# A change to a kernel

A Trainium2 kernel in raw Bass. Each change is traced through the code before it is run; then its result is given, and at the end why.

## The inputs

From the reference program:

~~~python
D_MODEL = 2048
BATCH = 1
SEQ = 1024
DEPTH = 1
CHUNK = 64
D_MIX = D_MODEL
EPS = 1e-6
A_WIDTH = D_MIX // 4
A_GROUPS = 4
A_GDIM = A_WIDTH // A_GROUPS
A_BLOCK = 128
B_HEAD_DIM = 64
B_HEADS = (D_MIX // 2) // B_HEAD_DIM
B_KV_HEADS = 4
B_GQA = B_HEADS // B_KV_HEADS
B_WIDTH = B_HEADS * B_HEAD_DIM
B_KV_WIDTH = B_KV_HEADS * B_HEAD_DIM
WINDOW = 128
WIN_CHUNKS = WINDOW // CHUNK
BAND = WIN_CHUNKS * CHUNK
C_WIDTH = D_MIX - A_WIDTH - B_WIDTH
POOL_SIZES = (2, 4, 8, 16)
C_GROUPS = 4
C_GDIM = C_WIDTH // C_GROUPS
REL_BUCKETS = 32
REL_MAX_DIST = 128
IN_SIZES = (A_WIDTH, A_WIDTH, A_WIDTH,
            B_WIDTH, B_KV_WIDTH, B_KV_WIDTH, B_WIDTH,
            C_WIDTH, C_WIDTH)
D_IN = A_WIDTH * 3 + B_WIDTH * 2 + B_KV_WIDTH * 2 + C_WIDTH * 2
kernel_name = "hybrid_gmlp_swa_pool_streaming_encoder"
_drawn_inputs = setup_inputs
def setup_inputs(seed: int = 0) -> dict:
    key = jax.random.key(seed)
    ks = jax.random.split(key, 13)
    f32 = jnp.float32
    n = lambda k, shape: jax.random.normal(k, shape, dtype=f32)
    return {
        "x": n(ks[0], (BATCH, SEQ, D_MODEL)),
        "norm_g": 1.0 + 0.1 * n(ks[1], (DEPTH, D_MODEL)),
        "w_in": n(ks[2], (DEPTH, D_MODEL, D_IN)) * D_MODEL ** -0.5,
        "a_ln_g": 1.0 + 0.1 * n(ks[3], (DEPTH, A_WIDTH)),
        "a_ln_b": 0.1 * n(ks[4], (DEPTH, A_WIDTH)),
        "a_w_s": n(ks[5], (DEPTH, A_GROUPS, A_BLOCK, A_BLOCK)) * A_BLOCK ** -0.5,
        "a_b_s": 1.0 + 0.1 * n(ks[6], (DEPTH, A_GROUPS, A_BLOCK)),
        "b_sinks": n(ks[7], (DEPTH, B_HEADS)),
        "rel_bias": 0.5 * n(ks[8], (REL_BUCKETS, B_HEADS)),
        "c_w_pool": n(ks[9], (DEPTH, C_GROUPS, C_GDIM, C_GDIM)) * C_GDIM ** -0.5,
        "c_scale": 1.0 + 0.1 * n(ks[10], (DEPTH, C_WIDTH)),
        "w_out": n(ks[11], (DEPTH, D_MIX, D_MODEL)) * D_MIX ** -0.5,
        "final_g": 1.0 + 0.1 * n(ks[12], (D_MODEL,)),
    }
def setup_inputs(seed=0):
    import zlib
    import numpy as np
    out = dict(_drawn_inputs(seed))
    spreads = {}
    factors = {'a_ln_g': 3.791,
     'a_ln_b': 3.707,
     'a_b_s': 2.991,
     'b_sinks': 33.159,
     'rel_bias': 3.246,
     'c_scale': 2.752}
    for name, (base, spread) in spreads.items():
        noise = np.random.default_rng([zlib.crc32(name.encode()), seed]).standard_normal(out[name].shape)
        drawn = base * np.exp(spread * noise) if base else spread * noise
        out[name] = __import__('jax').numpy.asarray(drawn.astype(out[name].dtype))
    for name, factor in factors.items():
        out[name] = (out[name] * factor).astype(out[name].dtype)
    return out
~~~

## The kernel

This version passes the check below. Parts that the changes do not touch are left out, as marked.

~~~python
import math
from contextlib import ExitStack
import numpy as np
import concourse.bass as bass
from concourse import mybir
ALU = mybir.AluOpType
ACT = mybir.ActivationFunctionType
AX = mybir.AxisListType
F32 = mybir.dt.float32
F32R = mybir.dt.float32r
P = 128
SEQ, D = 1024, 2048
HALVES = 2
HS = SEQ // HALVES
ST = HS // P
KT = D // P
# ... lines 17 to 26 left out
PAIRS = 7
PAIR_F, PAIR_TA, PAIR_TB, PAIR_C, PAIR_A, PAIR_O = range(6)
PRODUCTS = 7
STEPS = 2 * PRODUCTS
CHUNKS = PAIRS * STEPS
TOTAL = CHUNKS
# ... lines 33 to 57 stand in the diff
        for r in range(3):
# ... lines 59 to 66 stand in the diff
        if k == q:
            return n + ADDS[p][q] * (st + 1)
        n += ST * ADDS[p][k]
def first_copies(p, st):
    return ST * sum(1 for b in range(p) if early(b) and b < PAIR_O) + st + 1
def p1_copies(p, st):
    return ST * sum(1 if early(b) else 2 for b in range(p)) + (1 if early(p) else 2) * (st + 1)
def u_copies(p, st):
    return ST * sum(1 for b in range(p) if early(b)) + st + 1
PIECES = 32
PIECE_AT = tuple(step(PAIR_TA, 8) + m for m in range(16)) + tuple(step(PAIR_TB, 11) + m for m in range(16))
PIECE_OF = {t: m for m, t in enumerate(PIECE_AT)}
def piece(m):
# ... lines 80 to 95 stand in the diff
AT_NORM = ((15, 16), (19, 19))
AT_SGU = ((17, 18), (19, 20))
# ... lines 98 to 113 left out
def stage_table():
    stored, table, items, sums = [0] * STAGES, {}, 0, 0
    for t, kind, i, pairs in JOBS:
        before = tuple(stored)
# ... lines 118 to 135 left out
def wait_chain(eng, bank_done, group_done, n, st):
    if st == ST - 1:
        eng.wait_ge(group_done, 2 * n + 2)
    else:
        eng.wait_ge(bank_done[st], n + 1)
def tile_heads(i):
    return 8 * (i // 4) + i % 4, 8 * (i // 4) + 4 + i % 4
def build(nc, x, x_t, w_b, norm_g, ln_g, ln_b, w_s, b_s, sinks, rel_bias, one_hot, inv_count, w_pool,
# ... lines 144 to 150 left out
    with ExitStack() as ctx:
# ... lines 152 to 166 left out
        def sem(name):
            return ctx.enter_context(nc.semaphore(name))
# ... lines 169 to 203 left out
        at_stage = at[0]
# ... lines 205 to 210 left out
        def quad(name, offset):
            return place(name, [P, 4, HS], offset=offset)
        at_a = (at_op + 12 * kb, at_op + 28 * kb, at_x1, at_x1 + 4 * kb)
        at_b = (at_raw, at_raw + 4 * kb, at_va, at_ln)
        y11 = [quad("kv11", at_b[0]), quad("ta11", at_a[0]), quad("tb11", at_b[0]), quad("tc11", at_a[3]), quad("tg11", at_b[2]),
               quad("o11", at_a[1]), quad("u11", at_b[0])]
        y12 = [quad("va12", at_b[1]), quad("ta12", at_a[1]), quad("tb12", at_b[1]), quad("tc12", at_a[1]), quad("tg12", at_k),
               quad("o12", at_a[0]), quad("u12", at_b[1])]
        y21 = [quad("kv21", at_b[2]), quad("ta21", at_a[2]), quad("tb21", at_b[2]), quad("tc21", at_a[2]), quad("tg21", at_v),
               quad("o21", at_a[3]), quad("u21", at_b[2])]
        y22 = [quad("va22", at_stage), quad("ta22", at_a[3]), quad("tb22", at_b[3]), quad("tc22", at_a[0]), quad("tg22", at_bias),
               quad("o22", at_a[2]), quad("u22", at_b[3])]
        x_quads = {"a11": [quad(f"xa{h}", at_x1 + 4 * h * kb) for h in range(2)],
                   "a12": [quad(f"xb{h}", at_a[h]) for h in range(2)],
                   "a21": [quad("xc0", at_ln), quad("xc1", at_k + 8 * kb)],
# ... lines 226 to 233 stand in the diff
        va = (y12[PAIR_F], y22[PAIR_F])
        stage_c = place("stage_c", [P, 4, HS], F32R, offset=at_b[3])
# ... lines 236 to 254 left out
        minus_g_sb = sb("minus_g_sb", [P, KT])
# ... lines 256 to 262 left out
        ones = sb("ones", [P, P])
# ... lines 264 to 284 left out
        GATES = ((step(PAIR_TA, 10), y12[PAIR_TA], rstd_row[0], ACT.Silu), (step(PAIR_TA, 12), y22[PAIR_TA], rstd_row[1], ACT.Silu),
# ... lines 286 to 288 left out
                 (step(PAIR_A, 12), a_out[1], rstd_row[1], ACT.Gelu), (step(PAIR_O, 0), y21[PAIR_A], rstd_row[1], ACT.Silu))
        GATE_FROM = ((PAIR_TA, Q_S4), (PAIR_TA, Q_S3), (PAIR_TB, Q_A12), (PAIR_TB, Q_A22), (PAIR_C, Q_A12), (PAIR_C, Q_A22),
                     (PAIR_A, Q_A11), (PAIR_A, Q_S4), (PAIR_A, Q_S3), (PAIR_A, Q_A22))
# ... lines 292 to 301 stand in the diff
            j = 2 * (r % 2)
            return first[:, j, :], first[:, j + 1, :], second[:, j, :], second[:, j + 1, :]
# ... lines 304 to 311 left out
        N = [psum(f"n_bank{i}") for i in range(4)]
        e_banks = ctx.enter_context(nc.psum_tensor("e_bank", [P, 2, 512], F32))
        E = [e_banks[:, i, :] for i in range(2)]
        PT_bank, O_bank = T[0], T[1]
        SGU_BANKS = ((E[0], E[1], E[0], E[1]), (T[0], T[1], E[0], E[1]))
        act_warm = sem("act_warm")
# ... lines 318 to 325 stand in the diff
        a22_scaled, s3_made, s2_made, s1_made, s4_made = (sem("a22_scaled"), sem("s3_made"), sem("s2_made"),
                                                          sem("s1_made"), sem("s4_made"))
        rows_loaded, rows_squared = [sem(f"rows_loaded{i}") for i in range(2)], sem("rows_squared")
        ln_loaded = sem("ln_loaded")
        consts_loaded, consts_set = sem("consts_loaded"), sem("consts_set")
# ... lines 331 to 345 left out
        sums_made, s_hi_done, s_lo_done = sem("sums_made"), sem("s_hi_done"), sem("s_lo_done")
        stored = [sem(f"stored{i}") for i in range(STAGES)]
# ... lines 348 to 354 stand in the diff
        pool_in, pool_ready, c_done, a_done = sem("pool_in"), sem("pool_ready"), sem("c_done"), sem("a_done")
        first_res_loaded, res_loaded, res_added = sem("first_res_loaded"), sem("res_loaded"), sem("res_added")
# ... lines 357 to 364 left out
        def wait_weights(eng, J, part):
# ... lines 366 to 371 left out
            else:
                role = ROLE[p][j // 2]
                eng.wait_ge(w_loaded[BUFS[p][role]][j % 2], loaded(p, role, RAW_LOAD[p][j // 2]))
        def wait_stored(eng, kind, i, after=True, pairs=range(STAGES)):
# ... lines 376 to 385 left out
        def _(sp):
            def load_first(n, part):
# ... lines 388 to 397 stand in the diff
                for k in range(4):
                    q, i, hi, lo = first_slot(n, k)
                    sp.wait_ge(f_lo_done, first_index(n, k))
                    sp.dma_start(x_parts[q, i].rearrange("p h s -> p (h s)"),
# ... lines 402 to 410 stand in the diff
            def rows(a, n):
                return bass.AP(a.tensor, 0, [[0, P], [1, n]])
# ... lines 413 to 442 left out
            def save_job(kind, i):
# ... lines 444 to 460 left out
                else:
                    a11, a12 = sum_tiles(i)[0:2]
# ... lines 463 to 469 left out
            def load_s(n):
                p, j = divmod(n, STEPS)
                q = ORDERS[p][j // 2]
                parts = x_parts if p < PAIR_O else m_parts
                if n == STEPS * PAIR_O:
                    wait_stored(sp, "m", 7)
                if n == STEPS * PAIR_O + 1:
                    wait_stored(sp, "m", 13)
                if n == STEPS * PAIR_O + 3:
                    wait_stored(sp, "m", 15)
                if n == STEPS * PAIR_O + 4:
                    wait_stored(sp, "t", 3)
                if n == STEPS * PAIR_O + 5:
                    wait_stored(sp, "t", 7)
                for k in range(4):
                    b = 4 * n + k
                    if k < 3:
                        sp.wait_ge(s_free, 3 * (n - 2) + k + 1)
                    else:
                        sp.wait_ge(group_done, n - 2 + 1)
                    if n < STEPS + 2:
                        sp.wait_ge(f_saved[b % S_SLOTS], 16 * PRODUCTS)
                    sp.dma_start(s_ring[:, b % S_SLOTS, :, :].bitcast(F32).rearrange("p h s -> p (h s)"),
                                 parts[q, 4 * (j % 2) + k].rearrange("p h s -> p (h s)")
                                 ).then_inc(s_loaded[b % S_SLOTS], 16)
            def load_w(buf, p, block_of, c):
                sp.dma_start(Wb[buf][c][:], w_b[p, block_of, c]).then_inc(w_loaded[buf][c], 16)
            def split_done(n):
                sp.wait_ge(lo_done, split_index(n, split_parts(n) - 1) + 1)
            def sums_done(p, count):
                sp.wait_ge(w_summed, 8 * p + count)
            def pair_loads(n):
                p, j = divmod(n, STEPS)
# ... lines 503 to 509 stand in the diff
                        if j == 6 + c:
                            split_done(n)
                            load_w(third, p, B12, c)
# ... lines 513 to 558 left out
            def result_loads(n):
# ... lines 560 to 571 left out
                if n == STEPS * PAIR_A + 13:
                    sp.wait_ge(a_done, 1)
                    sp.dma_start(y11[PAIR_O][:], x_rows(0, 0)).then_inc(first_res_loaded, 16)
# ... lines 575 to 577 left out
                if n == STEPS * PAIR_O + 8:
                    sp.dma_start(y11[PAIR_O + 1][:], x_rows(0, 2)).then_inc(first_res_loaded, 16)
                if p >= PAIR_O:
                    i = 3 * (p - PAIR_O)
                    for k, (at_step, m, c) in enumerate(((6, 0, 1), (9, 1, 1), (12, 1, 0))):
                        if j == at_step:
                            if i + k > 0:
                                sp.wait_ge(res_added, i + k)
# ... lines 586 to 620 stand in the diff
                    load_bias(0)
                for t in ROWS_LOADED.get(n, ()):
                    load_rows(t)
                for half in range(HALVES):
                    if n == AT_TURN[half] + 2:
# ... lines 626 to 628 left out
                if J == PIECE_AT[15] + 1:
# ... lines 630 to 636 stand in the diff
                    for c, y, done, count in ((0, y11[PAIR_O], y_scaled, 4), (1, y12[PAIR_O], y_scaled, 8),
                                              (2, y11[PAIR_O + 1], y_normed, 4), (3, y12[PAIR_O + 1], y_normed, 8)):
# ... lines 639 to 671 left out
        def _(sc):
# ... lines 673 to 704 left out
            def second_scale(y, st, count):
                sc.wait_ge(y_inverted, count)
                sc.wait_ge(y_weighed, 4)
                sc.activation(y[:, st, :], y[:, st, :], ACT.Copy, scale=rstd_y[1][:, st:st + 1]).then_inc(y_scaled, 1)
            def split_hi(J, parts=(0, 1)):
                for part in parts:
                    wait_weights(sc, J, part)
                    if J >= 2:
                        sc.wait_ge(group_done, J - 1)
                    width = GW // split_parts(J)
                    part = slice(width * part, width * part + width)
                    sc.activation(w_hi[:, J % 2, part], w_source(J)[:, part], ACT.Copy).then_inc(hi_done, 1)
            def first_hi(n, k):
# ... lines 718 to 726 stand in the diff
                    sc.wait_ge(s1_made, i + 1)
                elif q == Q_S4:
                    sc.wait_ge(s4_made, i + 1)
                elif q == Q_S3:
                    sc.wait_ge(s3_made, i + 1)
                else:
                    sc.wait_ge(a22_scaled, i + 1)
                if n >= 2:
                    if k < 3:
                        sc.wait_ge(s_free, 3 * (n - 2) + k + 1)
                    else:
                        sc.wait_ge(group_done, n - 2 + 1)
                    sc.wait_ge(f_saved[i], 16 * (n // 2))
                if scale is None:
                    sc.activation(hi, src[:], ACT.Copy).then_inc(f_hi_done, 1)
                else:
                    sc.activation(hi, src[:], ACT.Copy, scale=scale).then_inc(f_hi_done, 1)
            def scale_a22(r):
                sc.wait_ge(a22_loaded[r // 4], 16)
                sc.activation(a22[r][:], a22[r][:], ACT.Copy, scale=gain(Q_A22, r)).then_inc(a22_scaled, 1)
# ... lines 747 to 750 left out
            def row_roots(half):
                sc.wait_ge(consts_set, 3)
# ... lines 753 to 755 left out
            def copy_rows(half):
                sc.wait_ge(rows_made, half + 1)
                sc.activation(rstd_row[half][:], E[1], ACT.Copy).then_inc(rows_copied, 1)
            def keys_values(half):
                sc.wait_ge(rstd_done, half + 1)
                sc.wait_ge(f_lo_done, 4 * STEPS)
# ... lines 762 to 768 stand in the diff
                    sc.activation(v2[:, st, :], y[:, 3 * P:4 * P], ACT.Copy, scale=scale).then_inc(v_evac, 1)
            def keys_hi(half):
                for pair, dst in ((0, k_hi[:, CHUNK + HS * half:CHUNK + HS * half + HS]), (1, k2_hi[:])):
# ... lines 772 to 774 left out
                    sc.activation(dst, T[pair][:], ACT.Copy).then_inc(k_hi_done, 1)
# ... lines 776 to 782 stand in the diff
                sc.wait_ge(ln_var, half + 1)
                sc.activation(root_ln[:], mean_var[:, :, 1], ACT.Sqrt, bias=eps_sb[:]).then_inc(ln_root, 1)
            def split_item(slot, src):
                sc.activation(slot, src, ACT.Copy).then_inc(s_hi_done, 1)
            def job(kind, i):
# ... lines 788 to 821 left out
                else:
                    a11, a12 = sum_tiles(i)[0:2]
# ... lines 824 to 827 left out
            def copy_first(p, sts):
# ... lines 829 to 832 left out
                for st in sts:
                    wait_chain(sc, bank_done, group_done, PRODUCTS * p + ORDERS[p].index(Q_A12), st)
                    sc.activation(y11[p][:, st, :], N[st][:], ACT.Copy).then_inc(first_copied, 1)
            def copy_p1(p, sts):
# ... lines 837 to 844 left out
                for st in sts:
                    wait_chain(sc, bank_done, group_done, PRODUCTS * p + ORDERS[p].index(Q_A11), st)
# ... lines 847 to 857 stand in the diff
                elif p == PAIR_O:
# ... lines 859 to 861 left out
                for st in sts:
                    sc.wait_ge(y_added, added(p, Q_S2, st))
                    sc.activation(y21[p][:, st, :], y12[p][:, st, :], ACT.Copy).then_inc(u_copied, 1)
            def copies_of(J, before):
                pp, jj = divmod(J - 1 if before else J, STEPS)
                sts = (ST - 1,) if before else range(ST - 1)
                if jj % 2 == 1:
                    q = ORDERS[pp][jj // 2]
                    if q == Q_A12 and early(pp) and pp < PAIR_O:
# ... lines 871 to 877 stand in the diff
                sc.activation(tile[:], tile[:], fn).then_inc(y_gated, 1)
            def query_hi(m):
                blk, half, i, tp = piece(m)
                p, q = q_from[blk][half]
                sc.wait_ge(y_added, added(p, q, i % 4))
# ... lines 883 to 886 left out
                sc.activation(q_hi[:], q_tiles[blk][half][:, i % 4, :], ACT.Copy).then_inc(q_hi_done, 1)
# ... lines 888 to 902 left out
            sc.wait_ge(consts_set, 1)
            sc.activation(root_ln[:], ones[:, 0:4], ACT.Copy).then_inc(act_warm, 1)
# ... lines 905 to 909 left out
            for J in range(TOTAL):
# ... lines 911 to 913 left out
                if J == 0:
                    for k in range(4):
                        split_hi(1, (k,))
# ... lines 917 to 923 stand in the diff
                        first_hi(J + 1, k)
                for t in ROWS_SQUARED.get(J, ()):
                    square_rows(t)
                if J == AT_TABLE + 1:
                    sc.wait_ge(table_made, 1)
                    sc.activation(table_sb[:], E[0][0:HEADS, 0:REL], ACT.Copy).then_inc(table_copied, 1)
# ... lines 930 to 956 left out
                        gate(n + 1, tile, fn)
# ... lines 958 to 964 stand in the diff
            last_square(0)
# ... lines 966 to 979 left out
        def _(ve):
# ... lines 981 to 985 left out
            def split_lo(J, parts=(0, 1)):
                for part in parts:
                    ve.wait_ge(hi_done, split_index(J, part) + 1)
                    width = GW // split_parts(J)
                    part = slice(width * part, width * part + width)
                    ve.tensor_tensor(w_lo[:, J % 2, part], w_source(J)[:, part], w_hi[:, J % 2, part].bitcast(F32),
                                     ALU.subtract).then_inc(lo_done, 1)
            def first_lo(n, k):
                q, i, hi, lo = first_slot(n, k)
                src, scale = first_source(q, i)
                ve.wait_ge(f_hi_done, first_index(n, k))
                if scale is None:
                    ve.tensor_tensor(lo, src[:], hi.bitcast(F32), ALU.subtract).then_inc(f_lo_done, 1)
# ... lines 999 to 1019 stand in the diff
                ve.reciprocal(rstd_col[:, half, :], root_row[:, half, :]).then_inc(rstd_done, 1)
                ve.wait_ge(rstd_done, half + 1)
                settle(ve.tensor_scalar(score_scale[:, half, :], rstd_col[:, half, :], DH ** -0.5, None, ALU.mult))
                ve.wait_ge(consts_set, 3)
# ... lines 1024 to 1026 left out
            def keys_lo(half):
                at = CHUNK + HS * half
                for pair, hi, lo in ((0, k_hi[:, at:at + HS], k_lo[:, at:at + HS]), (1, k2_hi[:], k2_lo[:])):
# ... lines 1030 to 1032 left out
                    ve.tensor_tensor(lo, T[pair][:], hi.bitcast(F32), ALU.subtract).then_inc(k_lo_done, 1)
# ... lines 1034 to 1072 left out
            def job(kind, i):
# ... lines 1074 to 1077 left out
                elif kind == "s":
                    a11, a12, m1, m2 = sum_tiles(i)
# ... lines 1080 to 1083 left out
                else:
                    a11, a12 = sum_tiles(i)[0:2]
                    split_item(n, a11, a11, tiles[0][:, 0, :])
                    split_item(n + 1, a12, a12, tiles[0][:, 1, :])
            def weight_sum(p, count, c, out, a, b, op, *loads):
                for role, k in loads:
                    ve.wait_ge(w_loaded[BUFS[p][role]][c], loaded(p, role, k))
                out, a, b = (Wb[BUFS[p][role]][c] for role in (out, a, b))
                ve.tensor_tensor(out[:], a[:], b[:], op).then_inc(w_summed, 1)
# ... lines 1093 to 1103 stand in the diff
                    if j == 2:
                        weight_sum(p, 2, 1, 2, 2, 1, ALU.subtract, (1, 1), (2, 1))
                    if j in (2, 3):
                        weight_sum(p, j + 1, j - 2, 1, 0, 2, ALU.subtract, (0, 2))
                    if j in (8, 9):
                        weight_sum(p, j - 3, j - 8, 2, 0, 2, ALU.subtract, (2, 2))
                    if j in (10, 11):
                        weight_sum(p, j - 3, j - 10, 1, 0, 1, ALU.subtract, (0, 3))
                else:
                    if j in (0, 1):
                        weight_sum(p, 2 * j + 1, j, 1, 2, 1, ALU.subtract, (1, 1), (2, 1))
                        weight_sum(p, 2 * j + 2, j, 0, 1, 0, ALU.add, (0, 1))
                    if j in (4, 5):
                        weight_sum(p, j + 1, j - 4, 1, 2, 0, ALU.subtract)
                    if j in (10, 11):
                        weight_sum(p, j - 3, j - 10, 0, 2, 0, ALU.subtract, (2, 2))
            def add(out, st, to):
                ve.tensor_tensor(out[:, st, :], N[st][:], to[:, st, :], ALU.add).then_inc(y_added, 1)
            def first_of_y21(p):
                if p == PAIR_TB:
                    ve.wait_ge(k_turned, 4)
# ... lines 1125 to 1134 stand in the diff
                elif p == PAIR_C:
                    wait_stored(ve, "t", 1)
                elif p == PAIR_A:
                    ve.wait_ge(pool_ready, 8)
                elif p == PAIR_O:
                    wait_stored(ve, "t", 5)
                else:
                    wait_stored(ve, "t", 7)
            def add_chain(p, q, sts):
# ... lines 1144 to 1146 left out
                for st in sts:
                    if q == Q_A11:
                        ve.wait_ge(p1_copied, p1_copies(p, st))
                        if p < PAIR_O:
                            ve.wait_ge(first_copied, first_copies(p, st))
                        else:
                            ve.wait_ge(y_added, added(p, Q_A12, st))
                        ve.tensor_tensor(y11[p][:, st, :], y11[p][:, st, :], y12[p][:, st, :], ALU.add
                                         ).then_inc(y_added, 1)
                        continue
                    wait_chain(ve, bank_done, group_done, n, st)
                    if q == Q_A12:
                        if early(p):
                            ve.wait_ge(first_res_loaded, 16 * (p - PAIR_O + 1))
                        else:
                            ve.wait_ge(p1_copied, p1_copies(p, st))
                        add(y11[p], st, y11[p])
                    elif q == Q_S2:
# ... lines 1165 to 1172 stand in the diff
                        else:
                            ve.wait_ge(y_added, added(p, Q_S3, st))
                            add(y22[p], st, y21[p])
                        add(y12[p], st, y12[p])
                    elif q == Q_S4:
                        ve.wait_ge(y_added, added(p, Q_S1, st))
                        add(y12[p], st, y12[p])
                    elif q == Q_S3:
                        if early(p):
                            ve.wait_ge(y_added, added(p, Q_S1, st))
                            ve.wait_ge(u_copied, u_copies(p, st))
                            add(y22[p], st, y22[p])
                            add(y21[p], st, y21[p])
                        else:
                            first_of_y21(p)
# ... lines 1188 to 1195 stand in the diff
                if k == 0:
                    ve.wait_ge(u_copied, u_copies(p, ST - 1))
                    ve.wait_ge(y_added, added(p, Q_S1, ST - 1))
                elif k == 1:
                    ve.wait_ge(y_added, added(p, Q_S3, ST - 2))
                elif p < PAIRS - 1:
                    ve.wait_ge(y_added, added(p, Q_A22, ST - 2))
                else:
                    ve.wait_ge(y_added, added(p, Q_S3, ST - 1))
                y = (y12, y22, y21)[k][p]
                ve.tensor_tensor(y[:], y[:], residual[:], ALU.add).then_inc(res_added, 1)
# ... lines 1207 to 1306 left out
            def second_root(st, n, count):
                ve.wait_ge(ssq_done, 7 * ST + st + n)
                ve.tensor_reduce(ssq_sum[1][:, st:st + n], ssq[1][:, st:st + n, :], AX.X, ALU.add).then_inc(ssq_summed, 1)
# ... lines 1310 to 1318 left out
            for k in range(4):
                split_lo(0, (k,))
                if k == 0:
                    ve.wait_ge(norm_g_loaded, 16)
                    settle(ve.tensor_scalar(minus_g_sb[:], norm_g_sb[:], -1.0, None, ALU.mult))
                first_lo(0, k)
# ... lines 1325 to 1332 stand in the diff
                if n == 0:
                    for k in range(4):
# ... lines 1335 to 1348 stand in the diff
                    split_lo(J + 1)
                if J in PIECE_OF and PIECE_OF[J] % 2 == 0:
# ... lines 1351 to 1353 left out
                        scale_rows(k)
                if J - 3 in PIECE_OF:
# ... lines 1356 to 1362 stand in the diff
                    ve.memset(k_hi[:, 0:CHUNK].bitcast(F32), 0.0)
                    ve.memset(k_lo[:, 0:CHUNK].bitcast(F32), 0.0)
                    settle(ve.memset(w_s_sb[64:128, :, 0:64], 0.0))
                for half in range(HALVES):
                    if J == AT_ROOT[half]:
# ... lines 1368 to 1430 left out
        def _(pe):
# ... lines 1432 to 1457 left out
            def bank_free(n, st):
# ... lines 1459 to 1461 left out
                q = ORDERS[p][at]
                if q == Q_A12 and early(p) and p < PAIR_O:
                    pe.wait_ge(first_copied, first_copies(p, st))
                elif q == Q_A11:
                    pe.wait_ge(p1_copied, p1_copies(p, st))
                else:
                    pe.wait_ge(y_added, added(p, q, st))
            def operand_ready(n, k):
                b = 4 * n + k
                if n < STEPS:
                    pe.wait_ge(f_lo_done, first_index(n, k))
# ... lines 1473 to 1478 left out
            def first_step():
                for k in range(4):
                    operand_ready(0, k)
                    weights_ready(0, k)
                    for st in range(ST):
                        pos = slice(P * st, P * st + P)
# ... lines 1485 to 1490 stand in the diff
                for st in range(ST):
# ... lines 1492 to 1600 left out
            def pool_map(u):
# ... lines 1602 to 1607 left out
                pe.matmul(E[1], w_pool_sb[:, j, :], aux[:], start=True, stop=True).then_inc(pool_ready, 1)
            for J in range(TOTAL):
# ... lines 1610 to 1615 stand in the diff
                if J - 2 in PIECE_OF:
# ... lines 1617 to 1686 left out
~~~

## The check

Each version is built for the chip and then run in the instruction-level simulator with its race detector on. The run must end, and the outputs must be finite and agree with the reference within bounds. A version can fail by a data race, a semaphore race, a deadlock, NaN or inf, wrong values, a read of memory that it has not written, or a refusal by the build. The simulator fills memory that was never written with NaN and refuses most reads of bytes that still belong to an earlier tile. The race detector takes semaphore waits and drains, with what follows from them, as order. Queue order serves between TensorE's matmuls and transposes, except in the row-tile case below; on another engine it does not order a compute instruction's write after an earlier compute instruction's read, whatever the distance. It also counts as data races, when nothing orders them, two engines on one PSUM bank and 32-partition quadrant, reads included; two matmuls from different row tiles of one tiling mode into one bank and quadrant; and two Pool instructions in which different Q7 cores both read or both write the same 16 partitions, the cores being counted from each operand's start partition. A wait on an engine's compute instruction covers its earlier compute instructions. Most reads of SBUF or PSUM bytes last written under another tensor's name are refused, padding included.

## Change 1, to the kernel above

~~~diff
--- before.py
+++ after.py
@@ -33,25 +33,29 @@
 Q_A12, Q_A11, Q_S2, Q_S1, Q_S4, Q_S3, Q_A22 = range(PRODUCTS)
 B11, B12, B21, B22 = range(4)
 KB = KT // 2
+WARM_UP = 20
 S_SLOTS = 8
 EARLY = (Q_A12, Q_A11, Q_S2, Q_S1, Q_S4, Q_S3, Q_A22)
 LATE = (Q_A11, Q_S2, Q_S3, Q_S1, Q_S4, Q_A12, Q_A22)
-ORDERS = (EARLY, EARLY, LATE, LATE, EARLY, EARLY, EARLY)
+FIRST = (Q_A11, Q_A12, Q_S3, Q_S2, Q_S1, Q_S4, Q_A22)
+ORDERS = (FIRST, EARLY, LATE, LATE, EARLY, EARLY, EARLY)
 def step(p, g):
     return STEPS * p + g
 def early(p):
-    return ORDERS[p] is EARLY
-FIRST_BLOCKS = tuple((B21, B11, B12) if early(p) else (B11, B12, B22) for p in range(PAIRS))
+    return ORDERS[p] is not LATE
+FIRST_BLOCKS = ((B11, B21, B12),) + tuple((B21, B11, B12) if early(p) else (B11, B12, B22) for p in range(1, PAIRS))
 BUFS = [(0, 1, 2)]
 for _p in range(1, PAIRS):
     _r = BUFS[-1]
     BUFS.append((_r[2], _r[0], _r[1]) if early(_p - 1) else (_r[1], _r[2], _r[0]))
-ROLE_LOADS = tuple((3, 1, 2) if early(p) else (1, 1, 2) for p in range(PAIRS))
-ROLE = tuple((0, 1, 1, 2, 0, 2, 1) if early(p) else (0, 0, 1, 1, 2, 2, 0) for p in range(PAIRS))
-RAW_LOAD = tuple((1, 1, 0, 0, 2, 0, 0) if early(p) else (1, 0, 0, 0, 1, 2, 0) for p in range(PAIRS))
+ROLE_LOADS = ((2, 2, 2),) + tuple((3, 1, 2) if early(p) else (1, 1, 2) for p in range(1, PAIRS))
+ROLE = ((0, 1, 1, 1, 2, 0, 1),) + tuple((0, 1, 1, 2, 0, 2, 1) if early(p) else (0, 0, 1, 1, 2, 2, 0)
+                                        for p in range(1, PAIRS))
+RAW_LOAD = ((1, 1, 0, 0, 0, 2, 0),) + tuple((1, 1, 0, 0, 2, 0, 0) if early(p) else (1, 0, 0, 0, 1, 2, 0)
+                                            for p in range(1, PAIRS))
 SUMS = tuple({4: 3, 5: 4, 6: 1, 7: 2, 10: 5, 11: 6, 12: 7, 13: 8} if early(p) else
              {2: 2, 3: 4, 4: 1, 5: 3, 6: 5, 7: 6, 12: 7, 13: 8} for p in range(PAIRS))
-SUMS = ({**SUMS[PAIR_F], 4: 2, 7: 3},) + SUMS[1:]
+SUMS = ({4: 1, 5: 2, 6: 3, 7: 4, 8: 5, 9: 6, 12: 7, 13: 8},) + SUMS[1:]
 def loaded(p, role, k):
     n = k
     for before in range(p):
@@ -59,8 +63,9 @@
             if BUFS[before][r] == BUFS[p][role]:
                 n += ROLE_LOADS[before][r]
     return 16 * (n - (1 if BUFS[p][role] == BUFS[0][0] else 0))
-ADDS = tuple({Q_A12: 1 if p >= PAIR_O or not early(p) else 0, Q_A11: 1 if early(p) else 0, Q_S2: 1, Q_S1: 2,
-              Q_S4: 1, Q_S3: 2 if early(p) else 1, Q_A22: 1} for p in range(PAIRS))
+ADDS = ({Q_A11: 0, Q_A12: 0, Q_S3: 0, Q_S2: 1, Q_S1: 2, Q_S4: 1, Q_A22: 1},) + tuple(
+    {Q_A12: 1 if p >= PAIR_O or not early(p) else 0, Q_A11: 1 if early(p) else 0, Q_S2: 1, Q_S1: 2,
+     Q_S4: 1, Q_S3: 2 if early(p) else 1, Q_A22: 1} for p in range(1, PAIRS))
 def added(p, q, st):
     n = sum(ST * sum(ADDS[b].values()) for b in range(p))
     for k in ORDERS[p]:
@@ -80,16 +85,18 @@
     return m // 16, m // 8 % 2, 4 * (m // 16) + m % 8 // 2, m % 2
 POOL_AT = step(PAIR_A, 0)
 POOL_UNITS = ((0, 0), (0, 1), (1, 0), (1, 1), (0, 2), (0, 3), (1, 2), (1, 3))
-FIRST_JOBS = {3: (0, 1, 2, 3), 4: (4, 5, 6, 7)}
-SUM_S1 = {4: (0, 1, 2, 3), 5: (4, 5, 6, 7)}
-SUM_S4 = {5: (0, 1, 2, 3), 6: (4, 5, 6, 7)}
+SCALE_A22 = {4: (0, 1, 2, 3), 5: (4, 5, 6, 7)}
+SUM_S3 = {3: (0, 1, 2, 3), 4: (4, 5, 6, 7)}
+SUM_S2 = {5: (0, 1, 2, 3), 6: (4, 5, 6, 7)}
+SUM_S1 = {7: (0, 1, 2, 3), 8: (4, 5, 6, 7)}
+SUM_S4 = {9: (0, 1, 2, 3), 10: (4, 5, 6, 7)}
 ROW_TILES = HALVES * ST
-ROWS_LOADED = {7: (0, 1), 9: (2, 3), 13: (4, 5), 15: (6, 7)}
-ROWS_SQUARED = {8: (0, 1), 10: (2, 3), 14: (4, 5), 16: (6, 7)}
-AT_ROOT = (10, 16)
-AT_ROWS = (11, 19)
+ROWS_LOADED = {9: (0, 1), 11: (2, 3), 13: (4, 5), 15: (6, 7)}
+ROWS_SQUARED = {10: (0, 1), 12: (2, 3), 14: (4, 5), 16: (6, 7)}
+AT_ROOT = (12, 16)
+AT_ROWS = (13, 19)
 AT_KV = (14, 17)
-AT_TURN = (14, 17)
+AT_TURN = (15, 18)
 AT_TABLE = 8
 AT_GELU = (13, 17)
 AT_STATS = (14, 18)
@@ -226,8 +233,6 @@
                    "a22": [quad(f"xd{h}", at_k + 4 * h * kb) for h in range(2)]}
         a11, a12, a21, a22 = ([x_quads[name][r // 4][:, r % 4, :] for r in range(KB)]
                               for name in ("a11", "a12", "a21", "a22"))
-        s2_quads = [quad("xs0", at_b[2]), quad("xs1", at_stage)]
-        s2_tile = [s2_quads[r // 4][:, r % 4, :] for r in range(KB)]
         row_tile = [place(f"rows{t}", [P, D], offset=((at_ln, at_k + 8 * kb), (at_x1, at_x1 + 4 * kb))[t // 4][t % 2])
                     for t in range(ROW_TILES)]
         kv = (y11[PAIR_F], y21[PAIR_F])
@@ -292,10 +297,10 @@
         def gain(q, i):
             return norm_g_sb[:, i:i + 1] if q in (Q_A11, Q_S3) else norm_g_sb[:, KB + i:KB + i + 1]
         def first_source(q, i):
-            tile = {Q_A12: a12, Q_A11: a11, Q_S2: s2_tile, Q_S1: a21, Q_S4: a12, Q_S3: a11, Q_A22: a22}[q][i]
+            tile = {Q_A12: a12, Q_A11: a11, Q_S2: a11, Q_S1: a21, Q_S4: a12, Q_S3: a11, Q_A22: a22}[q][i]
             return tile, gain(q, i) if q in (Q_A12, Q_A11, Q_S3) else None
         def first_slot(n, k):
-            q, i = EARLY[n // 2], 4 * (n % 2) + k
+            q, i = FIRST[n // 2], 4 * (n % 2) + k
             return q, i, s_ring[:, i, 0, :], s_ring[:, i, 1, :]
         def sum_tiles(r):
             first, second = ((y11[PAIR_TA], y21[PAIR_TA]), (y12[PAIR_TB], y22[PAIR_TB]), c_out, a_out)[r // 2]
@@ -318,8 +323,8 @@
         first_loaded = [sem(f"first_loaded{i}") for i in range(8)]
         hi_done, lo_done, group_done = sem("hi_done"), sem("lo_done"), sem("group_done")
         norm_g_loaded = sem("norm_g_loaded")
-        a12_loaded = [sem(f"a12_loaded{i}") for i in range(KB)]
-        a11_loaded, a21_loaded, a22_loaded = ([sem(f"{a}_loaded{h}") for h in range(2)] for a in ("a11", "a21", "a22"))
+        a11_loaded = [sem(f"a11_loaded{i}") for i in range(KB)]
+        a12_loaded, a21_loaded, a22_loaded = ([sem(f"{a}_loaded{h}") for h in range(2)] for a in ("a12", "a21", "a22"))
         bank_done = [sem(f"bank_done{i}") for i in range(ST)]
         f_hi_done, f_lo_done = sem("f_hi_done"), sem("f_lo_done")
         f_saved = [sem(f"f_saved{i}") for i in range(S_SLOTS)]
@@ -348,7 +353,7 @@
         s_loaded = [sem(f"s_loaded{i}") for i in range(S_SLOTS)]
         s_free = sem("s_free")
         w_loaded = [[sem(f"w_loaded{b}{c}") for c in range(2)] for b in range(3)]
-        w_summed = sem("w_summed")
+        w_summed, y11_summed, y21_summed = sem("w_summed"), sem("y11_summed"), sem("y21_summed")
         first_copied, p1_copied, u_copied = sem("first_copied"), sem("p1_copied"), sem("u_copied")
         y_added = sem("y_added")
         y_scaled_t, y_gated = sem("y_scaled_t"), sem("y_gated")
@@ -388,10 +393,10 @@
                 sp.dma_start(Wb[BUFS[0][0]][n][:, 512 * part:512 * part + 512],
                              w_b[0, FIRST_BLOCKS[0][0], n, :, 512 * part:512 * part + 512]
                              ).then_inc(first_loaded[4 * n + part], 16)
-            def load_a12(r):
-                sp.dma_start(a12[r][:], x_t[0, KB + r]).then_inc(a12_loaded[r], 16)
+            def load_a11(r):
+                sp.dma_start(a11[r][:], x_t[0, r]).then_inc(a11_loaded[r], 16)
             def load_quad(name, h, done):
-                half, k0 = {"a11": (0, 0), "a21": (1, 0), "a22": (1, KB)}[name]
+                half, k0 = {"a12": (0, KB), "a21": (1, 0), "a22": (1, KB)}[name]
                 sp.dma_start(x_quads[name][h][:], x_t[half, k0 + 4 * h:k0 + 4 * h + 4].rearrange("k p s -> p k s")
                              ).then_inc(done[h], 16)
             def save_first(n):
@@ -402,9 +407,9 @@
                                  s_ring[:, i, :, :].bitcast(F32).rearrange("p h s -> p (h s)")).then_inc(f_saved[i], 16)
             def load_rows(t):
                 if t == 0:
-                    sp.wait_ge(f_lo_done, 32)
+                    sp.wait_ge(f_lo_done, 40)
                 if t == 4:
-                    sp.wait_ge(f_lo_done, 48)
+                    sp.wait_ge(s4_made, KB)
                 if t >= 2:
                     sp.wait_ge(rows_squared, t - 1)
                 sp.dma_start(row_tile[t][:], x[P * t:P * t + P, :]).then_inc(rows_loaded[t % 2], 16)
@@ -503,7 +508,25 @@
                 first, second, third = BUFS[p]
                 following = p + 1 < PAIRS
                 for c in range(2):
-                    if early(p):
+                    if p == PAIR_F:
+                        if j == 1 + c:
+                            split_done(2 + c)
+                            load_w(second, p, B22, c)
+                        if j == 8 + c:
+                            sums_done(p, 5 + c)
+                            load_w(first, p, B22, c)
+                            split_done(n)
+                            load_w(third, p, B21, c)
+                        if j == 10 + c:
+                            sums_done(p, 7 + c)
+                            load_w(third, p + 1, FIRST_BLOCKS[p + 1][0], c)
+                        if j == 11 + c:
+                            split_done(10 + c)
+                            load_w(first, p + 1, FIRST_BLOCKS[p + 1][1], c)
+                        if j == 12 + c:
+                            split_done(n)
+                            load_w(second, p + 1, FIRST_BLOCKS[p + 1][2], c)
+                    elif early(p):
                         if j == c:
                             split_done(n)
                             load_w(first, p, B22, c)
@@ -586,35 +609,38 @@
                             sp.dma_start(residual[:], x_rows(m, 2 * (p - PAIR_O) + c)).then_inc(res_loaded, 16)
             load_first(0, 0)
             sp.dma_start(norm_g_sb[:], norm_g).then_inc(norm_g_loaded, 16)
-            load_a12(0)
+            load_a11(0)
             for r in range(1, KB):
                 load_first(r // 4, r % 4)
-                load_a12(r)
+                load_a11(r)
             second, third = BUFS[0][1:]
             load_w(second, 0, FIRST_BLOCKS[0][1], 0)
-            load_quad("a11", 0, a11_loaded)
+            load_quad("a12", 0, a12_loaded)
             save_first(0)
-            load_w(third, 0, FIRST_BLOCKS[0][2], 0)
             load_w(second, 0, FIRST_BLOCKS[0][1], 1)
-            load_quad("a11", 1, a11_loaded)
+            load_quad("a12", 1, a12_loaded)
             for n in range(CHUNKS):
                 J = n
                 save_jobs(J)
                 if n < STEPS - 1:
                     save_first(n + 1)
+                if n == 0:
+                    load_w(third, 0, FIRST_BLOCKS[0][2], 0)
+                    load_quad("a21", 0, a21_loaded)
+                if STEPS <= n + 2 < STEPS + 2:
+                    load_s(n + 2)
                 pair_loads(n)
-                if n == 0:
-                    load_quad("a21", 0, a21_loaded)
-                    load_quad("a22", 0, a22_loaded)
                 if n == 1:
                     load_w(third, 0, FIRST_BLOCKS[0][2], 1)
                     load_quad("a21", 1, a21_loaded)
+                    load_quad("a22", 0, a22_loaded)
+                if n == 2:
                     load_quad("a22", 1, a22_loaded)
                 if n == 5:
                     load_constants()
                 if n == AT_TABLE + 2:
                     save_table()
-                if n == 11:
+                if n == 13:
                     load_layer_constants()
                 if n == 12:
                     sp.wait_ge(table_stored, 16)
@@ -630,7 +656,7 @@
                     second_keys()
                 if J == PIECE_AT[15] + 3:
                     second_values()
-                if STEPS <= n + 2 < CHUNKS:
+                if STEPS + 2 <= n + 2 < CHUNKS:
                     load_s(n + 2)
                 result_loads(n)
                 if n == CHUNKS - 2:
@@ -718,9 +744,9 @@
                 q, i, hi, lo = first_slot(n, k)
                 src, scale = first_source(q, i)
                 if q == Q_A12:
-                    sc.wait_ge(a12_loaded[i], 16)
+                    sc.wait_ge(a12_loaded[i // 4], 16)
                 elif q == Q_A11:
-                    sc.wait_ge(a11_loaded[i // 4], 16)
+                    sc.wait_ge(a11_loaded[i], 16)
                 elif q == Q_S2:
                     sc.wait_ge(s2_made, i + 1)
                 elif q == Q_S1:
@@ -762,7 +788,10 @@
                 if half == 1:
                     sc.wait_ge(v2_saved, 16)
                 for st in range(ST):
-                    sc.wait_ge(y_added, added(PAIR_F, (Q_A11, Q_A22)[half], st))
+                    if half == 0:
+                        sc.wait_ge(y11_summed, st + 1)
+                    else:
+                        sc.wait_ge(y_added, added(PAIR_F, Q_A22, st))
                     scale, y = rstd_col[:, half, st:st + 1], kv[half][:, st, :]
                     sc.activation(y[:, 0:2 * P], y[:, 0:2 * P], ACT.Copy, scale=scale).then_inc(k_scaled, 1)
                     sc.activation(v[:, ST * half + st, :], y[:, 2 * P:3 * P], ACT.Copy, scale=scale).then_inc(v_evac, 1)
@@ -776,7 +805,7 @@
             def va_out(half):
                 sc.wait_ge(rstd_done, half + 1)
                 for st in range(ST):
-                    sc.wait_ge(y_added, added(PAIR_F, (Q_S4, Q_S3)[half], st))
+                    sc.wait_ge(y_added, added(PAIR_F, (Q_S4, Q_S1)[half], st))
                     sc.activation(va[half][:, st, :], va[half][:, st, :], ACT.Gelu, scale=rstd_col[:, half, st:st + 1]
                                   ).then_inc(va_evac, 1)
             def layer_root(half):
@@ -847,11 +876,12 @@
                     sc.activation(y12[p][:, st, :], N[st][:], ACT.Copy).then_inc(p1_copied, 1)
                     if not early(p):
                         sc.activation(y11[p][:, st, :], N[st][:], ACT.Copy).then_inc(p1_copied, 1)
+            def copy_s3(sts):
+                for st in sts:
+                    wait_chain(sc, bank_done, group_done, ORDERS[PAIR_F].index(Q_S3), st)
+                    sc.activation(y21[PAIR_F][:, st, :], N[st][:], ACT.Copy).then_inc(u_copied, 1)
             def copy_u(p, sts):
-                if p == PAIR_F:
-                    sc.wait_ge(s4_made, 4)
-                    sc.wait_ge(f_lo_done, 24)
-                elif p == PAIR_TA:
+                if p == PAIR_TA:
                     sc.wait_ge(rows_squared, ROW_TILES)
                 elif p == PAIR_A:
                     sc.wait_ge(o_evac, PIECES)
@@ -871,7 +901,9 @@
                         copy_first(pp, sts)
                     if q == Q_A11:
                         copy_p1(pp, sts)
-                    if q == Q_S2 and early(pp) and before:
+                    if q == Q_S3 and pp == PAIR_F:
+                        copy_s3(sts)
+                    if q == Q_S2 and early(pp) and pp > PAIR_F and before:
                         copy_u(pp, sts)
             def gate(n, tile, fn):
                 sc.wait_ge(y_scaled_t, n)
@@ -917,7 +949,7 @@
                         first_hi(1, k)
                 elif J + 1 < TOTAL:
                     split_hi(J + 1)
-                for r in FIRST_JOBS.get(J, ()):
+                for r in SCALE_A22.get(J, ()):
                     scale_a22(r)
                 if 0 < J < STEPS - 1:
                     for k in range(4):
@@ -958,7 +990,7 @@
                 for t, kind, i, pairs in JOBS:
                     if t == J:
                         job(kind, i)
-                if j == 2 * EARLY.index(Q_S2) + 1 and early(p):
+                if j == 2 * EARLY.index(Q_S2) + 1 and early(p) and p > PAIR_F:
                     copy_u(p, range(ST - 1))
                 if J == step(PAIR_O + 1, 12):
                     finish_first()
@@ -999,21 +1031,20 @@
                 else:
                     ve.scalar_tensor_tensor(out=lo, in0=src[:], scalar=scale, in1=hi.bitcast(F32), op0=ALU.mult,
                                             op1=ALU.subtract).then_inc(f_lo_done, 1)
-            def first_sums(rs):
-                for r in rs:
-                    ve.wait_ge(a21_loaded[r // 4], 16)
-                    ve.tensor_tensor(a11[r][:], a11[r][:], a21[r][:], ALU.subtract).then_inc(s3_made, 1)
-                for r in rs:
-                    ve.wait_ge(s3_made, r + 1)
-                    ve.wait_ge(a22_scaled, r + 1)
-                    ve.scalar_tensor_tensor(out=s2_tile[r][:], in0=a11[r][:], scalar=minus_g_sb[:, r:r + 1], in1=a22[r][:],
-                                            op0=ALU.mult, op1=ALU.add).then_inc(s2_made, 1)
+            def sum_s3(r):
+                ve.wait_ge(a21_loaded[r // 4], 16)
+                ve.tensor_tensor(a11[r][:], a11[r][:], a21[r][:], ALU.subtract).then_inc(s3_made, 1)
+                ve.wait_ge(s3_made, r + 1)
+            def sum_s2(r):
+                ve.wait_ge(a22_scaled, r + 1)
+                ve.scalar_tensor_tensor(out=a11[r][:], in0=a11[r][:], scalar=minus_g_sb[:, r:r + 1], in1=a22[r][:],
+                                        op0=ALU.mult, op1=ALU.add).then_inc(s2_made, 1)
+                ve.wait_ge(s2_made, r + 1)
             def sum_s1(r):
                 ve.scalar_tensor_tensor(out=a21[r][:], in0=a21[r][:], scalar=norm_g_sb[:, r:r + 1], in1=a22[r][:],
                                         op0=ALU.mult, op1=ALU.add).then_inc(s1_made, 1)
             def sum_s4(r):
-                ve.wait_ge(s2_made, r + 1)
-                ve.scalar_tensor_tensor(out=a12[r][:], in0=a12[r][:], scalar=gain(Q_S4, r), in1=s2_tile[r][:],
+                ve.scalar_tensor_tensor(out=a12[r][:], in0=a12[r][:], scalar=gain(Q_S4, r), in1=a11[r][:],
                                         op0=ALU.mult, op1=ALU.subtract).then_inc(s4_made, 1)
             def row_norms(half):
                 ve.wait_ge(root_done, half + 1)
@@ -1093,11 +1124,15 @@
                 ve.wait_ge(w_summed, 8 * p + count)
             def weight_sums(n):
                 p, j = divmod(n, STEPS)
-                if p == PAIR_F and j in (1, 2, 3, 4):
-                    if j in (1, 4):
-                        weight_sum(p, 1 if j == 1 else 3, j // 4, 2, 2, 1, ALU.subtract, (1, 1), (2, 1))
-                    if j in (2, 4):
-                        weight_sum(p, j, j // 4, 1, 0, 2, ALU.subtract, (0, 2))
+                if p == PAIR_F:
+                    if j in (3, 4):
+                        weight_sum(p, j - 2, j - 3, 1, 1, 2, ALU.subtract, (1, 2), (2, 1))
+                    if j in (5, 6):
+                        weight_sum(p, j - 2, j - 5, 1, 1, 0, ALU.add)
+                    if j in (7, 8):
+                        weight_sum(p, j - 2, j - 7, 2, 2, 0, ALU.subtract)
+                    if j in (10, 11):
+                        weight_sum(p, j - 3, j - 10, 1, 2, 1, ALU.subtract, (2, 2))
                 elif early(p):
                     if j == 1:
                         weight_sum(p, 1, 0, 2, 2, 1, ALU.subtract, (1, 1), (2, 1))
@@ -1125,10 +1160,7 @@
                 else:
                     wait_stored(ve, "t", 1)
             def first_of_y22(p):
-                if p == PAIR_F:
-                    ve.wait_ge(f_lo_done, 24)
-                    ve.wait_ge(s4_made, KB)
-                elif p == PAIR_TA:
+                if p == PAIR_TA:
                     ve.wait_ge(rows_squared, ROW_TILES)
                 elif p == PAIR_TB:
                     ve.wait_ge(mixed_done, 2 * ST)
@@ -1165,8 +1197,12 @@
                         ve.wait_ge(p1_copied, p1_copies(p, st))
                         add(y12[p], st, y12[p])
                     elif q == Q_S1:
-                        first_of_y22(p)
-                        if early(p):
+                        if p > PAIR_F:
+                            first_of_y22(p)
+                        if p == PAIR_F:
+                            ve.wait_ge(y21_summed, st + 1)
+                            add(y22[p], st, y21[p])
+                        elif early(p):
                             ve.wait_ge(y_added, added(p, Q_S2, st))
                             ve.wait_ge(u_copied, u_copies(p, st))
                             add(y22[p], st, y12[p])
@@ -1188,8 +1224,18 @@
                             ve.wait_ge(y_added, added(p, Q_S2, st))
                             add(y21[p], st, y12[p])
                     else:
-                        ve.wait_ge(y_added, added(p, Q_S3, st))
+                        ve.wait_ge(y_added, added(p, Q_S1 if p == PAIR_F else Q_S3, st))
                         add(y21[p], st, y21[p])
+            def sum_y11(st):
+                ve.wait_ge(first_copied, first_copies(PAIR_F, st))
+                ve.wait_ge(p1_copied, p1_copies(PAIR_F, st))
+                ve.tensor_tensor(y11[PAIR_F][:, st, :], y11[PAIR_F][:, st, :], y12[PAIR_F][:, st, :], ALU.add
+                                 ).then_inc(y11_summed, 1)
+            def sum_y21(st):
+                ve.wait_ge(u_copied, u_copies(PAIR_F, st))
+                ve.wait_ge(y_added, added(PAIR_F, Q_S2, st))
+                ve.tensor_tensor(y21[PAIR_F][:, st, :], y21[PAIR_F][:, st, :], y12[PAIR_F][:, st, :], ALU.add
+                                 ).then_inc(y21_summed, 1)
             def add_residual(p, k):
                 i = 3 * (p - PAIR_O) + k
                 ve.wait_ge(res_loaded, 16 * (i + 1))
@@ -1325,8 +1371,6 @@
             for n in range(CHUNKS):
                 J = n
                 p, j = divmod(n, STEPS)
-                if n == 4:
-                    weight_sums(n)
                 if n > 0 and j % 2 == 0:
                     was_p, was = divmod(n // 2 - 1, PRODUCTS)
                     add_chain(was_p, ORDERS[was_p][was], (ST - 1,))
@@ -1335,14 +1379,25 @@
                         split_lo(1, (k,))
                         first_lo(1, k)
                 if 0 < n < STEPS - 1:
-                    split_lo(J + 1)
-                    first_sums(FIRST_JOBS.get(n, ()))
-                    for k in range(4):
-                        first_lo(n + 1, k)
+                    if n <= 8:
+                        weight_sums(n)
+                    for r in SUM_S3.get(n, ()):
+                        sum_s3(r)
+                    for r in SUM_S2.get(n, ()):
+                        sum_s2(r)
                     for r in SUM_S1.get(n, ()):
                         sum_s1(r)
                     for r in SUM_S4.get(n, ()):
                         sum_s4(r)
+                    split_lo(J + 1)
+                    for k in range(4):
+                        first_lo(n + 1, k)
+                if n == 5:
+                    for st in range(ST):
+                        sum_y11(st)
+                if n == 8:
+                    for st in range(ST):
+                        sum_y21(st)
                 if J - 1 in PIECE_OF:
                     softmax_scores(PIECE_OF[J - 1])
                 if STEPS <= J + 1 < TOTAL:
@@ -1356,7 +1411,7 @@
                     values_out(PIECE_OF[J - 3])
                 if J - 1 in PIECE_OF:
                     softmax_norm(PIECE_OF[J - 1])
-                if n != 4:
+                if n > 8:
                     weight_sums(n)
                 if J == 13:
                     ve.wait_ge(ln_loaded, 16 * 4)
@@ -1485,6 +1540,10 @@
                         mm = three(N[st][:], (s_ring[:, k, 0, pos], s_ring[:, k, 1, pos]),
                                    (w_tile(w_hi, 0, 512 * k, 512), w_tile(w_lo, 0, 512 * k, 512)), k == 0, False)
                     mm.then_inc(s_free if k < 3 else group_done, 1)
+            def warm_up():
+                pe.wait_ge(consts_set, 1)
+                for i in range(WARM_UP):
+                    pe.matmul(E[1][:, 0:P], ones[:], ones[:], start=True, stop=True)
             def pair_step(n):
                 J = n
                 p, c = n // STEPS, n % 2
@@ -1610,6 +1669,7 @@
                 if J == TOTAL - 2:
                     last_product()
                 elif J == 0:
+                    warm_up()
                     first_step()
                 elif J < TOTAL - 2:
                     pair_step(J)
~~~

### Trace

1. The hunks, in order.
- Tables: pair 0 takes order `FIRST`; new `FIRST_BLOCKS`, `ROLE`, `ROLE_LOADS`, `RAW_LOAD`, `SUMS`, `ADDS` rows for pair 0.
- Schedules: `SUM_S3/S2/S1/S4`, `SCALE_A22`, later rows, roots, turns.
- `s2_tile` removed; S2 is built in place in `a11`.
- `a11` loads per tile, `a12` per quad.
- `load_rows` waits changed; `pair_loads` gains a pair-0 branch; `load_s(14)`, `load_s(15)` precede `pair_loads`; `load_layer_constants` moves to 13.
- ScalarE: `keys_values`, `va_out`, `copy_s3`, `copy_u`.
- VectorE: sums, `weight_sums`, `sum_y11`, `sum_y21`, loop order; semaphores `y11_summed`, `y21_summed`.
- TensorE: `warm_up` into `E[1]`.

2. Weight algebra, pair 0, `BUFS[0]=(0,1,2)`. Buffers start as B11, B21, B12. Steps 0,1 use B11 with A11; steps 2,3 B21 with A12. Buffer 1 reloads B22 at j=1,2. Sums 1,2: buffer 1 = B22−B12, for S3 (steps 4,5). Sums 3,4: buffer 1 = B22−B12+B11, for S2 (steps 6,7). Sums 5,6: buffer 2 = B12−B11, for S1 (steps 8,9). At j=8,9 buffer 0 gets B22 (S4, steps 10,11) and buffer 2 gets B21. Sums 7,8: buffer 1 = B21−(B22−B12+B11), for A22 (steps 12,13). With P1=A11B11: y11=P2+P1; y12=P1+P6; y21=P7+that; y12+=P5, y22=P5+y21; y12+=P3; y21+=A22·(B21−T2). These are the Winograd combinations. S3=a11−a21 unscaled, S2=−g·S3+A22, S1=g·a21+A22, S4=g·a12−S2 agree.

3. Load counts. `loaded` subtracts 1 for buffer 0: `RAW_LOAD` 2 at S4 gives 16, the single B22 load on `w_loaded[0][c]`. Buffer 1 gets B21, B22 (2); buffer 2 gets B12, B21 (2); `ROLE_LOADS` (2,2,2) matches. `BUFS[1]=(2,0,1)`: `third`, `first`, `second` are roles 0, 1, 2, matching `FIRST_BLOCKS[1][0..2]`. Each later DMA on one semaphore is issued after a wait that covers a reader of the earlier one, so no count is ambiguous.

4. Do weight overwrites follow their readers? B22 into buffer 1 half c waits `split_done(2+c)`, covering hi and lo. Sum 1 (n=3) waits that load. Sum 3 (n=5) writes buffer 1 half 0, last read by `split_lo(4)` at n=3; sum 2 at n=4 ends in `ve.wait_ge(w_summed, 2)`, covering it. Sum 4 (n=6) against `split_lo(5)` at n=4: covered by sum 3's wait. Sum 5 (n=7) reads buffer 0, writes buffer 2, whose reader sum 1 was waited on. B22 into buffer 0 waits `sums_done(p, 5+c)`; B21 into buffer 2 waits `split_done(8+c)`. Sum 7 (n=10) overwrites what `split_lo(6)` read at n=5, covered by sum 4's wait; sum 8 by sum 7's. Pair-1 loads: buffer 2 after sums 7,8, buffer 0 after `split_done(10+c)`, buffer 1 after `split_done(12+c)`. All ordered.

5. In-place operand sums, same engine.
- `sum_s3(0..3)` at n=3 overwrites `a11`, read by `first_lo(0)`; `add_chain(A11,(3,))` at n=2 waits `p1_copied`, which follows `group_done` 2, and TensorE waited `f_lo_done` for steps 0,1. Covers r=4..7 too.
- `sum_s2(0..3)` at n=5 overwrites what `first_lo(4)` read at n=3; sum 3's wait directly before covers it. r=4..7 at n=6: `first_lo(5)` at n=4, covered by sum 3's and sum 4's waits.
- `sum_s1` at n=7,8 overwrites `a21`, read by `sum_s3`, which waited on itself; `a22_scaled` was waited on in `sum_s2`.
- `sum_s4` at n=9,10: `a12` was read at n≤2, `a11` made under `ve.wait_ge(s2_made, r + 1)`.

6. Result adds. `ADDS[0]` gives `added`: S2 1..4, S1 6,8,10,12 (base 4), S4 13..16, A22 17..20, total 20 against 4·8=32 before; every use goes through `added`. `add_chain` for A11 still contains an add on `y11` at `q == Q_A11`, which would increment `y_added` although `ADDS` says 0.

7. Following that branch. `add_chain` prints: `if q == Q_A11:` wait `p1_copied`; `if p < PAIR_O: ve.wait_ge(first_copied, first_copies(p, st))`; add; `continue`. The diff has no hunk there. Lines 1144 to 1146 are left out; they set `n`, and LATE pairs already have `Q_A11: 0`, so some return for a product without adds has to stand there. Whether it tests `ADDS[p][q]` or `early(p)` is not printed. Under the `ADDS` form, A11, A12 and S3 of pair 0 are skipped. Under an `early` form, VectorE at n=1 or 2 would wait `first_copied` 1, made after step 3, which needs `first_lo(3)` at n=2, behind the st=3 wait: a deadlock. The verdict cannot rest on that unseen line.

8. Correction to step 5, first item. If `add_chain` returns for A11, the `p1_copied` wait does not exist, and the cover must come from elsewhere. At n=3 `weight_sums(3)` precedes `sum_s3`: sum 1 ends in `ve.wait_ge(w_summed, 1)`, covering `first_lo(0)` and `first_lo(1)`. Those waited `f_hi_done`, so ScalarE's reads of `a11` are covered as well.

9. `bank_free` for step pairs: for S3 of pair 0 it reaches `pe.wait_ge(y_added, added(p, q, st))`. `added(0, Q_S3, st)` = 0 + 0 + 0·(st+1) = 0. The new reader of `N[st]` after S3 is `copy_s3` on ScalarE, signalling `u_copied`. The printed `bank_free` has branches for A12 (`first_copied`) and A11 (`p1_copied`) only, and no hunk touches it. So S2's first matmul into `N[st]` at step 6 waits on nothing there.

10. Does another wait order it? ScalarE calls `copies_of(6, True)` for st=3 at J=6, and for st 0..2 at J=5. TensorE step 6 waits `f_lo_done` for step 6 and `lo_done` of split 6, whose hi halves ScalarE issues in J=5. If `copies_of(5, False)` comes before `first_hi(6,k)` it would stall on `bank_done` of step 5; either way it concerns st 0..2 only. The st=3 copy waits `group_done` 6 and is issued in J=6, after everything step 6 needs from ScalarE. VectorE's inputs for step 6 come at n=5: `split_lo(6)`, `first_lo(6)`; none waits `u_copied`, first waited in `sum_y21` at n=8. Step 6's write to `N[3]` is therefore unordered against `copy_s3`'s read of `N[3]`. Lines 1459 to 1461 precede `q = ORDERS[p][at]`, so they cannot plausibly branch on q, and unchanged code had no reason to wait `u_copied` here. The Trainium skill, "PSUM — Partial Sum Buffer", states that two engines on one bank and quadrant collide and must be kept apart by semaphore.

11. Remaining places. `warm_up` waits `consts_set` 1, as the ScalarE read of `ones` does; fp32 operands into PSUM are legal, and later TensorE writes to `E[1]` follow in queue order. `sum_y11` at n=5 reads `y12`; S2's add overwrites it at n=7,8, after sum 4's wait. `sum_y21` reads `y12`, and S1's adds wait `y21_summed`. `load_rows(0)` waits `f_lo_done` 40 (step 9, last `a21` reader); `load_rows(4)` waits `s4_made` 8, covering the last `a11` readers.

12. Weighing. The weight ring and operand sums close. The printed lines leave `copy_s3`'s read of `N[3]` unordered against the step-6 matmul, which the race detector should report on any schedule. A deadlock depends on the unprinted guard of step 7 and ranks below. The forecast is a PSUM data race.

Verdict before the run: it fails with a data race (chance of passing: 14 in 100).

### Result

The version failed with a data race.

~~~text
PsumBankConflict: PSUM bank conflict (core 0): PE WRITE(n_bank0) and the earlier Activation READ(n_bank0) both use PSUM bank 2, partitions 0-31, and nothing orders them: the earlier instruction is Activation instruction #64 and engine PE is only synchronized with Activation instructions through #60.
Prior Instruction I-1643 : ACT Activation wait:S[bank_done0]>=3 out=[dt.float32@kv21_91_set:[[2048, 128], [1, 512]]] in=[dt.float32@n_bank0_set:[[512, 128], [1, 512]], 0, 1, 0] func=ActivationFunctionType.Copy  update:S[u_copied]++1
Current Instruction I-6197 :  PE Matmult wait:S[lo_done]>=17 out=[dt.float32@n_bank0_set:[[512, 128], [1, 512]]] in=[dt.float32r@w_hi_49_set:[[4096, 128], [1, 512]], dt.float32r@s_ring_51_set:[[8192, 128], [1, 128]]] start_tensor_calc=True stop_tensor_calc=False tile_size=(128, 128) tile_position=(0, 0) 
~~~

## Trying a fix

Step 9 found it: for S3 of pair 0, `bank_free` waits `y_added` for 0. The message's pair is `copy_s3` reading `n_bank0` (`bank_done0` at 3, updating `u_copied`) and the PE write to it; step 10 dwelt on `N[3]`, but all four banks need `u_copied`.

~~~diff
--- before.py
+++ after.py
@@ -1520,4 +1520,6 @@
                 elif q == Q_A11:
                     pe.wait_ge(p1_copied, p1_copies(p, st))
+                elif q == Q_S3 and p == PAIR_F:
+                    pe.wait_ge(u_copied, u_copies(p, st))
                 else:
                     pe.wait_ge(y_added, added(p, q, st))
~~~

For pair 0 `u_copies(p, st)` is `st + 1`, the increment of the copy out of `N[st]`, so each bank's reuse follows its read. The copies wait only for steps 4 and 5, and ScalarE should reach the last one in J=6 without step 6, so no cycle is expected. The remaining risk is a second fault later in the change, in the moved row, constant or turn stages, whose code is partly left out. Chance of passing: 66 in 100.

The patched version failed with a data race.

~~~text
RaceCondition: Single-core race (core 0)
WRITE(bias_60) without proper synchronization with prior op WRITE(rows3_116) that updates rows_loaded1 to 32, but this WRITE only waited on rows_loaded1 >= 16. Both are SDMA packets (numbered per (queue, engine) ring, over the whole run, in the order their producers registered them): prior is packets on HWDGE queue of SP (qSPDynamicHW) engines 0,1,2,3,4,5,6,7,8,9,10,11,12,13,14,15 (#98 on engine 0); current is packets on HWDGE queue of SP (qSPDynamicHW) engines 0,1,2,3,4,5,6,7,8,9,10,11,12,13,14,15 (#109 on engine 0): the two DMAs spray these bytes over their engines differently (or the simula [cut]
[cut]
~~~

### A second try, on top of the first

The first fault is gone and another that it hid shows. The DMA into `bias_60` follows the DMA into `rows3_116`, which takes `rows_loaded1` to 32, while SP's order reaches only 16, tile 1's load; the rest is cut. Change 1 moved rows 2 and 3 from loading at 9 and squaring at 10 to 11 and 12, but `load_bias(0)` stayed at n=12. There SP waits `table_stored` and, in `load_s(14)`, step 12, which needs nothing of the squares in J=12. A repair must make SP wait until ScalarE has squared tiles 2 and 3: `rows_squared` at 4. Waiting `rows_loaded` alone would leave the read of the square open. Placed before `load_bias(0)`, the wait also precedes `load_layer_constants` at 13, which likely reuses the other row slot.

~~~diff
--- before.py
+++ after.py
@@ -644,4 +644,5 @@
                     load_layer_constants()
                 if n == 12:
+                    sp.wait_ge(rows_squared, ST)
                     sp.wait_ge(table_stored, 16)
                     load_bias(0)
~~~

`load_rows` waits `t - 1` before reusing tile t-2's slot, so the count is one per tile and 4 covers tiles 0 to 3. ScalarE should square tiles 2 and 3 in J=12 after `first_hi(13, k)`, needing only loads that SP issued at n=11, so no cycle is expected. The wait orders both loads and squares before the bias and layer loads. The moved turns at 15 and 18 rest on code left out and could hide a third fault. Chance of passing: 64 in 100.

The patched version passed the check.

The run confirms both waits together and their freedom from deadlock; the patched version was not run on a chip. The `rows_squared` wait was never run without the `u_copied` wait. Both cure their faults. SP now stands at n=12 until tiles 2 and 3 are squared. That `load_layer_constants` reuses the other row slot was a guess at left-out lines, and no run tested it alone.

## Why change 1 failed

Two engines on one bank and quadrant need an ordering, as the check states. In the passing kernel `ADDS` counted 2 for S3, so the `y_added` wait covered VectorE's adds, then the readers of the bank.

A DMA may overwrite a buffer that an earlier DMA filled and a compute instruction reads only behind an order, such as a wait, that follows the earlier DMA's completion and that reader; across DMA engines the queue orders nothing. Before the change the squares ran at J=10, ahead of `first_hi(12, k)` at J=11. `save_first(12)` waited on `f_lo_done`, which follows that step, so SP at n=12 was behind them.

A chip is exposed to the first fault too: the Trainium skill, "PSUM — Partial Sum Buffer", states that such an overlap raises a collision error and mostly gives the reader wrong data. Whether the overlap occurs in time on a chip is not run.

The trace in hindsight. Step 9 decided the first fault. Step 10 followed `N[3]` and left st 0..2 undecided; the first message shows that the copy for st=0 is uncovered too.

Step 5 is false in "`add_chain(A11,(3,))` at n=2 waits `p1_copied`"; step 8 corrected it to sum 1's `w_summed` wait.

Step 11 checked the waits inside `load_rows`, but not what SP loads over the row tiles afterwards: `load_bias(0)` stayed at 12 while the squares of tiles 2 and 3 moved there.

Step 7 rested on left-out lines of `add_chain`. The patched version leaves them unchanged and passes, so the deadlock raised there does not arise. Step 10 guessed at the left-out head of `bank_free` and left ScalarE's order within J=5 open; the first message confirms that nothing there covers the copy.

To carry over. When a change hands the evacuation of a PSUM bank to another engine or semaphore, recompute the wait TensorE makes before reusing that bank. A count that now evaluates to 0 orders nothing. When a change moves the use of a buffer to later steps, recheck every load that overwrites it, because its order may have come from the old distance.
